# A change to a kernel

A Trainium2 kernel in Tile. Each change is traced through the code before it is run; then its result is given, and at the end why.

## The inputs

From the reference program:

~~~python
D_MODEL = 1024
BATCH = 1
SEQ = 2048
DEPTH = 1
CHUNK = 64
N_LEFT_CHUNKS = 8
A_HEADS = 8
A_HEAD_DIM = 64
A_WIDTH = A_HEADS * A_HEAD_DIM
REL_CLIP = 128
R_HEADS = 8
R_KEY_DIM = 64
R_VAL_DIM = 128
R_QK_WIDTH = R_HEADS * R_KEY_DIM
R_V_WIDTH = R_HEADS * R_VAL_DIM
ROPE_BASE = 10000.0
NORM_EPS = 1e-6
GN_EPS = 1e-5
NEG_INF = -1e30
IN_SPLITS = (A_WIDTH, A_WIDTH, A_WIDTH, A_WIDTH, R_QK_WIDTH, R_QK_WIDTH, R_V_WIDTH, R_V_WIDTH, D_MODEL, D_MODEL)
IN_WIDTH = 4 * A_WIDTH + 2 * R_QK_WIDTH + 2 * R_V_WIDTH + 2 * D_MODEL
kernel_name = "hybrid_chunk_attn_retention_gated"
_drawn_inputs = setup_inputs
def setup_inputs(seed: int = 0) -> dict:
    key = jax.random.key(seed)
    ks = jax.random.split(key, 10)
    x = jax.random.normal(ks[0], (BATCH, SEQ, D_MODEL), jnp.float32)
    norm_gain = 1.0 + 0.01 * jax.random.normal(ks[1], (DEPTH, D_MODEL), jnp.float32)
    w_in = jax.random.normal(ks[2], (DEPTH, D_MODEL, IN_WIDTH), jnp.float32) * D_MODEL ** -0.5
    rel_bias = 0.5 * jax.random.normal(ks[3], (DEPTH, A_HEADS, 2 * REL_CLIP + 1), jnp.float32)
    gn_gain = 1.0 + 0.01 * jax.random.normal(ks[4], (DEPTH, R_V_WIDTH), jnp.float32)
    w_out_attn = jax.random.normal(ks[5], (DEPTH, A_WIDTH, D_MODEL), jnp.float32) * A_WIDTH ** -0.5
    w_out_ret = jax.random.normal(ks[6], (DEPTH, R_V_WIDTH, D_MODEL), jnp.float32) * R_V_WIDTH ** -0.5
    w_out = jax.random.normal(ks[7], (DEPTH, D_MODEL, D_MODEL), jnp.float32) * D_MODEL ** -0.5
    final_gain = 1.0 + 0.01 * jax.random.normal(ks[8], (D_MODEL,), jnp.float32)
    return {"x": x, "norm_gain": norm_gain, "w_in": w_in, "rel_bias": rel_bias,
            "gn_gain": gn_gain, "w_out_attn": w_out_attn, "w_out_ret": w_out_ret,
            "w_out": w_out, "final_gain": final_gain}
def setup_inputs(seed=0):
    import zlib
    import numpy as np
    out = dict(_drawn_inputs(seed))
    spreads = {}
    factors = {'norm_gain': 7.951, 'rel_bias': 5.108, 'gn_gain': 8.0, 'final_gain': 5.996}
    for name, (base, spread) in spreads.items():
        noise = np.random.default_rng([zlib.crc32(name.encode()), seed]).standard_normal(out[name].shape)
        drawn = base * np.exp(spread * noise) if base else spread * noise
        out[name] = __import__('jax').numpy.asarray(drawn.astype(out[name].dtype))
    for name, factor in factors.items():
        out[name] = (out[name] * factor).astype(out[name].dtype)
    return out
~~~

## The kernel

This version passes the check below. Parts that the changes do not touch are left out, as marked.

~~~python
from collections import deque
from contextlib import ExitStack
import numpy as np
import concourse.bass as bass
import concourse.tile as tile
from concourse import mybir
from concourse._compat import with_exitstack
from concourse.masks import make_identity
F32 = mybir.dt.float32
F32R = mybir.dt.float32r
BF16 = mybir.dt.bfloat16
I32 = mybir.dt.int32
# ... lines 13 to 17 left out
P = 128
SEQ = 2048
DM = 1024
CHUNK = 64
HEADS = 8
HD = 64
DV = 128
B = 512
NB = SEQ // B
T = 256
WIN = 640
ROPE_BASE = 10000.0
NORM_EPS = 1e-6
GN_EPS = 1e-5
MASK = 1e30
RSQRT_MAGIC = 1597463007.0
C_QA, C_KA, C_VA, C_GA = 0, 512, 1024, 1536
C_QR, C_KR, C_VR, C_GR = 2048, 2560, 3072, 4096
C_MA, C_MR = 5120, 6144
ORDERS = {"p": (0, 4, 1, 2, 3, 5, 6), "g": (0, 1, 3, 2, 4, 5, 6)}
ORDERS["h"] = (0, 5, 1, 2, 4, 3, 6)
ORDERS["f"] = LAST = (0, 3, 1, 2, 4, 5, 6)
ORDERS["s"], ORDERS["o"], ORDERS["l"] = (0, 4, 3, 1, 2, 5, 6), (0, 4, 1, 2, 3, 5, 6), (0, 4, 1, 2, 5, 6, 3)
AHEAD = 3
PARTS = 8
RAWS = 3
# ... lines 44 to 50 stand in the diff
PR_BUFS = 4
ATT_FILLS = (1.0, 1.0)
PV_LAG = 3
RET_FILLS = (1.9, 2.2)
# ... lines 55 to 60 stand in the diff
ONE = 31
@with_exitstack
def hybrid_kernel(
    ctx: ExitStack,
    tc: tile.TileContext,
    x: bass.AP,
    norm_gain: bass.AP,
    w_in: bass.AP,
    rel_rev: bass.AP,
    gn_gain: bass.AP,
    w_out_attn: bass.AP,
    w_out_ret: bass.AP,
    w_out: bass.AP,
    final_gain: bass.AP,
    rot_k: bass.AP,
    rot_q: bass.AP,
    dmask: bass.AP,
    kdecay: bass.AP,
    onehot: bass.AP,
    out: bass.AP,
):
    nc = tc.nc
    gammas = [1.0 - 2.0 ** (-5.0 - h) for h in range(HEADS)]
    const = ctx.enter_context(tc.tile_pool(name="const", bufs=1))
    res = ctx.enter_context(tc.tile_pool(name="res", bufs=1))
    wp = ctx.enter_context(tc.tile_pool(name="wp", bufs=1))
    small = ctx.enter_context(tc.tile_pool(name="small", bufs=4))
    ps_acc = ctx.enter_context(tc.tile_pool(name="ps_acc", bufs=4, space=PSUM))
    dram = ctx.enter_context(tc.tile_pool(name="dram", bufs=1, space=DRAM))
    phase = [None]
    epool, xpool = [None], [None]
# ... lines 92 to 95 left out
    def C(name, dt=F32):
        return wp.tile([P, 512], dt, tag="c", bufs=CS, name=name)
    def E(name, dt=F32, shape=(P, 512)):
        return epool[0].tile(list(shape), dt, tag="e", name=name)
    def TR(name):
        return xpool[0].tile([P, 512], F32, tag="tr", name=name)
    def D(name, shape, dt=F32):
        return dram.tile(list(shape), dt, name=name)
    def open_phase(name, e_bufs, tr_bufs=0):
        st = ExitStack()
        phase[0] = st
        epool[0] = st.enter_context(tc.tile_pool(name=f"e_{name}", bufs=e_bufs, reuse_waits="tile"))
        if tr_bufs:
            xpool[0] = st.enter_context(
                tc.tile_pool(name=f"tr_{name}", bufs=tr_bufs, space=PSUM, reuse_waits="tile")
# ... lines 111 to 157 left out
    def rsqrt(v, y, tmp, hv):
# ... lines 159 to 163 left out
        if v.shape[-1] == 1:
# ... lines 165 to 168 left out
        for _ in range(3):
# ... lines 170 to 172 left out
    def split(dst_h, dst_l, src, eng=None):
        act.copy(dst_h, src)
        (eng or dve).tensor_tensor(dst_l, src, r32(dst_h), ALU.subtract)
    PRODUCTS = [(0, "b11", "x"), (4, "t2", "y"), (5, "t3", "v"), (1, "b21", "x"),
                (3, "t1", "z"), (2, "t4", "w"), (6, "b22", "z")]
# ... lines 178 to 187 left out
    def later(n, fn):
        order[0] += 1
        deferred.append((steps[0] + n, order[0], fn, free[0]))
        deferred.sort(key=lambda e: e[:2])
    def emit(at=0):
        _, _, fn, was = deferred.pop(at)
# ... lines 194 to 196 left out
    def put(lag, dst, src):
        later(lag, lambda: dma(dst, src))
    def soon(n, fn):
        later(n, fn) if ahead[0] else fn()
    def flush():
        while at := [n for n, e in enumerate(deferred) if not e[3]]:
            emit(at[0])
    class Chunk:
        def __init__(self, job, c):
            self.job, self.c = job, c
            self.raw, self.parts, self.b = None, {}, None
            self.ps, self.started, self.done, self.got = {}, set(), set(), {}
        def load(self, js=None):
            self.raw = self.raw or []
            for j in range(self.job.kh) if js is None else js:
                raw = wp.tile([P, 4, T], F32, tag="raw", bufs=RAWS, name=f"raw_{self.job.name}_{self.c}_{j}")
                (dma if self.job.resident else act.dma_start)(raw, self.job.stream(self.c, j))
                self.raw.append(raw)
        def half(self, j, c):
            if self.job.paired[self.c]:
                return self.raw[j].rearrange("p k (i h c) -> p k h i c", i=4, h=2)[:, :, c]
            return self.raw[j][:, :, c * P:(c + 1) * P]
        def shaped(self, t):
            return t.rearrange("p k (i c) -> p k i c", i=4) if self.job.paired[self.c] else t
        def make(self, key, src, eng):
            name = f"{self.job.name}_{self.c}_{key}"
            ws = [wp.tile([P, 4, P], F32R, tag="p", bufs=PARTS, name=f"w{i}_{name}") for i in "hl"]
            wh, wl = (self.shaped(w) for w in ws)
            act.copy(wh, src)
            soon(LO_LAG if strict[0] else 0, lambda: eng.tensor_tensor(wl, src, r32(wh), ALU.subtract))
# ... lines 227 to 242 left out
    SUMS_OF = (("t1", "b12", "b11"), ("t2", "b22", "t1"), ("t3", "b12", "b22"), ("t4", "b21", "t2"))
    SUM_AT = {
        "p": {0: ("t1", "t2"), 4: ("t3",), 3: ("t4",)},
        "g": {0: ("t1", "t2"), 2: ("t3",), 6: ("t4",)},
        "f": {0: ("t1", "t2"), 2: ("t3",), 6: ("t4",)},
        "first": {0: ("t1",), 3: ("t2",), 2: ("t3",), 5: ("t4",)},
        "second": {1: ("t1", "t2"), 2: ("t3",), 5: ("t4",)},
        "s": {0: ("t1",), 3: ("t2",), 1: ("t3",), 2: ("t4",)},
        "o": {0: ("t1", "t2"), 4: ("t3",), 3: ("t4",)},
        "l": {0: ("t1", "t2"), 4: ("t3",), 2: ("t4",)},
        "h": {0: ("t1", "t2", "t3"), 5: ("t4",)},
        "loose": {0: ("t1", "t2", "t3"), 3: ("t4",)},
    }
    class Strassen(Chunk):
# ... lines 257 to 259 left out
        def sum(self, dst, one, two, ring=None):
            b = self.b
            if dst in b:
                return
            name = f"{dst}_{self.job.name}_{self.c}"
            t = wp.tile([P, 4, P], F32, tag="t", bufs=SUMS, name=name) if ring is None else \
                ring(name).rearrange("p (k c) -> p k c", k=4)
            b[dst] = self.shaped(t)
            pool.tensor_tensor(b[dst], b[one], b[two], ALU.subtract)
        def before(self):
# ... lines 270 to 272 left out
            for k, q in enumerate(((1, 1), (1, 0), (0, 1), (0, 0)) if last else ((0, 0), (1, 1), (1, 0), (0, 1))):
                later(1 + 3 * k, lambda q=q: load(q))
        def sums(self, n):
            if self.b is None and len(self.raw or ()) == 2:
                self.b = {f"b{j + 1}{c + 1}": self.half(j, c) for j in range(2) for c in range(2)}
            for s in SUMS_OF:
                if s[0] in SUM_AT[self.job.orders[self.c] if strict[0] else "loose"].get(n, ()):
                    early = (self.c >= self.job.front or self.c == 0 and s[0] != "t4") and (
                        self.job.orders[self.c] != "h" or s[0] != "t3")
                    self.sum(*s, None if early else E)
        def prepare(self, n):
            self.sums(n)
            for s in SUMS_OF:
                if s[0] == PRODUCTS[n][1]:
                    self.sum(*s)
            late = pool if n in self.job.lo_pool else dve
            self.make(n, self.b[PRODUCTS[n][1]], late)
# ... lines 290 to 297 left out
        def gather(self, n):
# ... lines 299 to 305 left out
            elif n == 1:
                dve.tensor_tensor(self.u2, ps["y"], self.u2, ALU.add)
            elif n == 2:
                self.u3 = C(f"u3_{name}")
                dve.tensor_tensor(self.u3, ps["v"], self.u2, ALU.add)
            elif n == 3:
                self.epilogue(0, 0, ps["x"], True)
            elif n == 6:
                dve.tensor_tensor(self.u2, ps["z"], self.u2, ALU.add)
                self.epilogue(0, 1, self.u2, False)
            if n in (2, 4) and {2, 4} <= done:
                c22 = C(f"c22_{name}")
                dve.tensor_tensor(c22, ps["z"], self.u3, ALU.add)
                self.epilogue(1, 1, c22, False)
            if n in (2, 4, 5) and {2, 4, 5} <= done:
                dve.tensor_tensor(self.u3, ps["w"], self.u3, ALU.add)
                self.epilogue(1, 0, self.u3, False)
    class Side(Strassen):
        def __init__(self, job, c, a):
            super().__init__(job, c)
            self.a, self.tag = a, f"_{a}"
        def bank(self, name):
            if name not in self.ps:
                self.ps[name] = ACC(f"ps_{self.job.name}_{self.c}_{name}_{self.a}")
            return self.ps[name]
        def epilogue(self, i, j, src, ps):
            self.job.epilogue(self.c, i, j, src, ps, self.a)
    class Rows(Strassen):
        def __init__(self, job, c):
            super().__init__(job, c)
            self.sides = [Side(job, c, a) for a in range(2)]
# ... lines 337 to 386 stand in the diff
            wh, wl = (
                wp.tile([P, 4, P], F32R, tag="p", bufs=PARTS, name=f"w{i}_{name}")
                .rearrange("p k c -> p (k c)").rearrange("p (k c) -> p k c", k=2)
                for i in "hl"
            )
# ... lines 392 to 397 stand in the diff
            wh, wl = self.parts.pop(at)
            for side in self.sides:
                o = side.bank(bank)
                first = bank not in side.started and kk == 0
                for k in range(2):
                    for t in range(2):
                        tok = slice((2 * side.a + t) * P, (2 * side.a + t + 1) * P)
                        rh, rl = (R[m][i][:, 2 * kk + k, tok] for i in range(2))
                        for q, (r, w) in enumerate(((rh, wh), (rh, wl), (rl, wh))):
                            pe.matmul(
                                o[:, t * T:(t + 1) * T], r, w[:, k, :],
                                start=first and k + t + q == 0, stop=kk == 1 and k + t + q == 4,
                                skip_group_check=True,
                            )
                    if k == 0:
                        yield True
                if kk:
                    side.started.add(bank)
                    side.gather(n)
                if side.a == 0:
                    yield True
    class Plain(Chunk):
        def at(self, n):
            kh = self.job.kh
            return n // (2 * kh), n // kh % 2, n % kh
        def prepare(self, n):
            c, i, j = self.at(n)
            if i == 0:
                self.make((c, j), self.half(j, c), dve)
# ... lines 427 to 437 left out
    class Front(Chunk):
        def prepare(self, n):
# ... lines 440 to 446 left out
            dve.tensor_tensor(ws[1], src, r32(ws[0]), ALU.subtract)
# ... lines 448 to 454 left out
    class Job:
        def __init__(self, name, n, stream, epilogue, lo_pool=(), kh=2, resident=None, before=None, front=0, rows=()):
# ... lines 457 to 459 left out
            self.when = 0 if not resident else 2 * (kh - 1)
            self.lead = 1 if not resident else kh
            kind = lambda c: Plain if resident else Front if name == "p0" and c < front else \
                Rows if c in rows else Strassen
            self.chunks = [kind(c)(self, c) for c in range(n)]
            per = range(4 * kh) if resident else ORDERS[name[0]]
# ... lines 466 to 476 left out
            seq = [(c, k) for c in range(front, n) for k in (
                per if resident else ORDERS[self.orders[c]] if c not in rows else
                [(m, kk) for m in ORDERS["g"] for kk in range(2)])]
            if front:
                seq[:0] = [(c, n) for n in LAST for c in range(front)] if name == "p1" else [
                    (c, (i, j, h)) for i in range(2) for j in range(2) for c in range(front) for h in range(2)
                ]
                if name == "p1":
                    seq[1], seq[2] = seq[2], seq[1]
            self.seq = [(self.chunks[c], n) for c, n in seq]
            self.size = 4 * len(self.seq)
    ready = [0]
    seq = []
    def prime(n):
        while ready[0] < min(n, len(seq)):
            _, ch, k = seq[ready[0]]
            ch.prepare(k)
            ready[0] += 1
            if ahead[0] and strict[0] and ready[0] + 1 < len(seq):
                _, ch, k = seq[ready[0] + 1]
                if isinstance(ch, Strassen):
                    ch.sums(k)
    def dense(jobs):
        chunks = [ch for job in jobs for ch in job.chunks]
        following = dict(zip(chunks, chunks[1:]))
        starts = [k for k, (job, ch, n) in enumerate(seq) if isinstance(ch, Plain) and ch.at(n)[2] == 0]
        count, begins = {}, {}
# ... lines 504 to 510 stand in the diff
                sooner.pop(begins[ch] - lead)
        two_.raw, three.raw = [], []
        at = begins[one]
        sooner[at - 9], sooner[at - 6] = (one, [0]), (one, [1])
        first_out = jobs[-1].chunks[0]
        at = begins[first_out]
        for lead in RAW_LEADS:
            sooner.pop(at - lead)
        sooner[at - 8], sooner[at - 5] = (first_out, [0]), (first_out, [1])
        operands = {begins[ch] - 2: ch for ch in begins if ch.job.before}
        for at, (job, ch, n) in enumerate(seq):
            free[0] = job.name[0] == "g"
            count[ch] = count.get(ch, 0) + 1
            if at in sooner:
# ... lines 525 to 531 stand in the diff
                _, ch2, n2 = seq[starts.pop(0)]
                ch2.before(n2)
            if at in operands:
                operands[at].before()
            for _ in ch.product(n):
                yield True
                free[0] = job.name[0] == "g"
            for fn in hooks.get((job.name, ch.c, n), ()):
                fn()
            yield True
    def step():
        steps[0] += 1
        while deferred and deferred[0][0] <= steps[0]:
            emit()
        going = next(stream[0], None) is not None
        free[0] = False
        while deferred and not going:
            emit()
        return going
    def fill(n):
        credit[0] += n
        while credit[0] >= 1.0 and steps[0] < limit[0] and step():
            credit[0] -= 1.0
        credit[0] = min(credit[0], 1.0)
    def run_to(n):
        while steps[0] < n and step():
            pass
# ... lines 559 to 566 left out
    def start_up():
        nc.scalar.dma_start(ng, norm_gain.rearrange("o (k p) -> p (o k)", p=P))
        act.mul(ng, ng, DM ** 0.5)
        ch = jobs[0].chunks[:2]
        xa, xb = ([[E(f"x{i}_{t}_{f}") for f in range(2)] for t in range(4)] for i in "ab")
        junks = [C(f"junk_{k}") for k in range(2)]
        raws = [wp.tile([P, 4, T], F32, tag="raw", bufs=RAWS, name=f"raw_f{n}") for n in range(3)]
        for c in jobs[0].chunks[:3]:
            c.raw = []
        left, right = slice(0, P), slice(P, T)
        ch[0].b = {"b11": raws[0][:, :, left], "b12": raws[0][:, :, right],
                   "b21": raws[1][:, :, left], "b22": raws[1][:, :, right]}
        ch[1].b = {"b11": raws[2][:, :, left], "b12": raws[2][:, :, right]}
# ... lines 580 to 582 left out
        def quarter(c, key):
            j, h = int(key[1]) - 1, int(key[2]) - 1
            dma(ch[c].b[key], w_cols(w_in, jobs[0].cols[c], 2, j)[:, :, h * P:(h + 1) * P])
        ss = {i: small.tile([P, 4, 2], F32, tag="ss", bufs=2, name=f"ss_{i}") for i in "ab"}
        nn = {i: [small.tile([P, 4], F32, tag=f"n{v}", bufs=2, name=f"n{v}_{i}") for v in range(4)] for i in "ab"}
        def squares(xs, i, t, on_dve=False):
            for f in range(2):
                junk = junks[on_dve].bitcast(BF16)[:, 512 * f:512 * f + 512]
                if on_dve:
                    dve.tensor_tensor_reduce(
                        junk, xs[t][f], xs[t][f], 1.0, 0.0, ALU.mult, ALU.add, ss[i][:, t, f:f + 1]
                    )
                else:
                    act.activation(junk, xs[t][f], AF.Square, accum_out=ss[i][:, t, f:f + 1])
        def chain(i, t0, t1):
            deviation(ss[i][:, t0:t1], *(n[:, t0:t1] for n in nn[i]))
        def scale(xs, i, t, f, on_act=False):
            r = nn[i][0][:, t:t + 1]
            if on_act:
                act.mul(xs[t][f], xs[t][f], r)
            else:
                dve.tensor_scalar(xs[t][f], xs[t][f], r, None, ALU.mult)
        def turn(ps, k, xs, f, ts=range(4)):
            for t in ts:
                pe.transpose(ps[:, t * P:(t + 1) * P], xs[t][f][:, k * P:(k + 1) * P], ident)
        def hi(m, k, ps, g):
            act.activation(R[m][0][:, k, :], ps, AF.Copy, scale=ng[:, g:g + 1])
        def lo(m, k, ps, g):
# ... lines 611 to 618 stand in the diff
            quarter(c, "b11")
            quarter(c, "b12")
        rows(xb, B, 0)
        rows(xb, B, 1)
        for c in range(2):
            quarter(c, "b21")
            quarter(c, "b22")
            rows(xb, B, 2 + c)
        ps = [TR(f"pa0_{k}") for k in range(4)]
        for t0 in (0, 2):
            for t in (t0, t0 + 1):
                squares(xa, "a", t)
            if t0:
                prime(1)
            chain("a", t0, t0 + 2)
            for t in (t0, t0 + 1):
                scale(xa, "a", t, 0, t == 3)
            for k in range(4):
                turn(ps[k], k, xa, 0, (t0, t0 + 1))
            if not t0:
                for t in (0, 1):
                    scale(xa, "a", t, 1)
        squares(xb, "b", 0)
# ... lines 642 to 649 left out
        a11 = [E(f"a11_{k}") for k in range(4)]
        for k in range(4):
            act.activation(a11[k], ps[k], AF.Copy, scale=ng[:, k:k + 1])
# ... lines 653 to 657 left out
        squares(xb, "b", 2, True)
        squares(xb, "b", 3)
        chain("b", 0, 4)
        for k in range(4):
            hi(1, k, ps[k], 4 + k)
            lo(1, k, ps[k], 4 + k)
        prime(6)
        a12 = [E(f"a12_{k}") for k in range(4)]
        run_to(16)
        for f in (0, 1):
            for t in range(4):
                scale(xb, "b", t, f, t % 2)
        prime(8)
        for k in range(4):
            act.activation(a12[k], ps[k], AF.Copy, scale=ng[:, 4 + k:5 + k])
        run_to(24)
        ps = [TR(f"p21_{k}") for k in range(4)]
        for k in range(4):
            turn(ps[k], k, xb, 0)
        for k in range(4):
            hi(6, k, ps[k], k)
            lo(6, k, ps[k], k)
            if k == 1:
# ... lines 681 to 687 stand in the diff
        run_to(36)
        ps = [TR(f"p22_{k}") for k in range(4)]
        for k in range(4):
            turn(ps[k], k, xb, 1)
        for k in range(4):
# ... lines 693 to 699 stand in the diff
        for k in range(4):
            dve.scalar_tensor_tensor(s1[k], ps[k], ng[:, 4 + k:5 + k], a21[k], ALU.mult, ALU.add)
            to_parts(4, k, s2[k])
        run_to(52)
        prime(17)
        for k in range(4):
            to_parts(5, k, s3[k])
        run_to(56)
        prime(18)
        for k in range(2):
            to_parts(6, k, s4[k])
        run_to(60)
        for k in range(2, 4):
            to_parts(6, k, s4[k])
        run_to(64)
        prime(19)
        for k in range(4):
            to_parts(3, k, s1[k])
    def second_half(at):
        ss = small.tile([P, 8, 2], F32, tag="ss8", bufs=1, name="ss8")
        rs = small.tile([P, 8], F32, tag="rs8", bufs=1, name="rs8")
        def norm(t):
            xs = [E(f"xn_{t}_{f}") for f in range(2)]
# ... lines 723 to 728 left out
        def chain():
            tiny = TR("tiny")
            y = tiny[:, 0:8]
            tmp, v = (small.tile([P, 8], F32, tag=f"{n}8", bufs=1, name=f"{n}8") for n in "tv")
# ... lines 733 to 736 left out
        def piece(k):
            tiles = {}
            def fetch(i, f):
                a = tiles[i, f] = E(f"xs_{k}_{i}_{f}", shape=(P, 4, P))
# ... lines 741 to 757 left out
            def first():
                s1 = tiles["s1"] = E(f"s1_{k}")
                pool.tensor_tensor(s1, tiles[1, 0], tiles[1, 1], ALU.add)
                store(2, tiles[1, 1], 2)
                store(3, s1, 4)
            def second():
                a11 = tiles[0, 0]
                s2 = tiles["s2"] = E(f"s2_{k}")
                dve.tensor_tensor(s2, tiles["s1"], a11, ALU.subtract)
                dve.tensor_tensor(tiles[1, 0], tiles[1, 0], a11, ALU.subtract)
                store(0, a11, 2)
                store(4, s2, 4)
                store(5, tiles[1, 0], 4)
            def third():
                a12 = tiles[0, 1]
                s4 = E(f"s4_{k}")
                pool.tensor_tensor(s4, a12, tiles["s2"], ALU.subtract)
                store(1, a12, 2)
                store(6, s4, 4)
# ... lines 777 to 785 left out
    def refill(m, k, src, lag, low=None):
# ... lines 787 to 789 left out
        later(lag + 2, lambda: (low or dve).tensor_tensor(wl, r32(wl), r32(wh), ALU.subtract))
    def reload(n):
        m, at = PRODUCTS[n][0], LAST.index(n)
# ... lines 793 to 795 left out
    def w_cols(w, col, n, j):
        rows = w.shape[1] // n
        return w[0, rows * j:rows * j + rows, col:col + T].rearrange("(k p) f -> p k f", p=P)
    def w_stream(w, cols, n=2):
        def stream(c, j):
            return w_cols(w, cols[c], n, j)
# ... lines 802 to 804 left out
    def two(name, shape=(P, 512)):
        return [E(f"{n}_{name}", F32R, shape) for n in "hl"]
    def ep_qa(cc, b, j, src, ps):
        p = 2 * cc + j
        def go():
            qh, ql = two(f"qa_{b}_{p}")
            act.mul(qh, src, -0.125)
            def rest():
                dve.scalar_tensor_tensor(ql, src, -0.125, r32(qh), ALU.mult, ALU.subtract)
# ... lines 814 to 817 left out
    def ep_ka(cc, b, j, src, ps):
        p = 2 * cc + j
        def go():
            kh, kl = two(f"ka_{b}_{p}")
            act.copy(kh, src)
            def rest():
                dve.tensor_tensor(kl, src, r32(kh), ALU.subtract)
# ... lines 825 to 835 left out
    def ep_va(cc, b, j, src, ps, a):
        parts = src.rearrange("p (t q u d) -> p q u t d", t=2, q=2, u=2)
        vt = []
        def high(q):
            vt.append(E(f"vat_{b}_{a}_{j}_{q}", F32R, (P, 2, 2, P)))
            act.copy(vt[q][:, :, :, 0:HD], parts[:, q])
        def low(q):
            dve.tensor_tensor(vt[q][:, :, :, HD:P], parts[:, q], r32(vt[q][:, :, :, 0:HD]), ALU.subtract)
            for u in range(2):
                dst = vascr[4 * j + 2 * q + u][b][:, T * a:T * a + T]
                put(PUT, r32(dst), r32(vt[q][:, u]).rearrange("p t c -> p (t c)"))
# ... lines 847 to 853 left out
        for t, src in zip(tables[kind, cc, b], two_):
            dma(t, src[:, b * B:(b + 1) * B])
    firsts = {}
    def ep_rotated(kind):
        def epilogue(cc, b, j, src, ps):
# ... lines 859 to 866 left out
            ts = [E(f"t{n}_{nm}") for n in range(2)]
            def cross(n):
                dve.tensor_tensor(ts[n], xs[1 - n], s, ALU.mult)
            def own(n):
                dve.tensor_tensor(xs[n], xs[n], c, ALU.mult)
            def both(n):
                dve.tensor_tensor(xs[n], xs[n], ts[n], ALU.add if n else ALU.subtract)
            late = 0 if b % 2 else ROT_LATE
            for n in range(2):
                later(late + 1 + n, lambda n=n: cross(n))
                later(late + 3 + 2 * n, lambda n=n: own(n))
                later(late + 4 + 2 * n, lambda n=n: both(n))
            (keys if kind == "k" else queries)(cc, b, xs, nm, late)
        return epilogue
    def parted(xs, nm, at, eng, dst):
        ws = {}
        def high(n):
            ws[n] = two(f"{nm}_{n}")
            act.copy(ws[n][0], xs[n])
        def low(n):
            eng.tensor_tensor(ws[n][1], xs[n], r32(ws[n][0]), ALU.subtract)
            for i in range(2):
                put(PUT, dst(i, n), halves(ws[n][i]))
# ... lines 890 to 892 left out
    def queries(cc, b, xs, nm, late):
        parted(xs, nm, late + 9, dve, lambda i, h: r32(qrscr[cc][b][:, :, :, h, i]).rearrange("u i c t -> (i c) u t"))
    def keys(cc, b, xs, nm, late):
        parted(xs, nm, late + 9, pool, lambda i, h: r32(krscr[cc][b][:, i, :, :, h]).rearrange("u i c t -> (i c) u t"))
        def turn(u):
# ... lines 898 to 904 left out
            def high(n):
                kt.append(E(f"kdt_{nm}_{u}_{n}", F32R, (P, 2, 2, P)))
                act.copy(kt[n][:, :, :, 0:HD], pk[:, 2 * n:2 * n + 2])
            def low(n):
                dve.tensor_tensor(
                    kt[n][:, :, :, HD:P], pk[:, 2 * n:2 * n + 2], r32(kt[n][:, :, :, 0:HD]), ALU.subtract
# ... lines 911 to 915 left out
        for u in range(2):
            later(late + 15 + 4 * u, lambda u=u: turn(u))
    def ep_vr(cc, b, j, src, ps, a):
# ... lines 919 to 922 left out
        def centred():
            sm = small.tile([P, 4], F32, tag="vsum", name=f"vsum_{nm}")
            vv.append(E(f"vrt_{nm}", shape=(P, 4, DV)))
# ... lines 926 to 929 left out
        def high():
            vv.extend(two(f"vr_{nm}", (P, 4, DV)))
            act.copy(vv[1], vv[0])
        def low():
            pool.tensor_tensor(vv[2], vv[0], r32(vv[1]), ALU.subtract)
# ... lines 935 to 940 left out
    def ep_gate(dst, silu):
        def epilogue(cc, b, j, src, ps):
# ... lines 943 to 952 left out
            put(8, dst[2 * cc + j][b], g)
        return epilogue
    def projection(name, s, kinds, lo_pool=(), front=0):
        rows = [c for c, (col, _, _) in enumerate(kinds) if col in (C_VA, C_VR)]
        cols = [col + (2 * T if c in rows else T) * cc for c, (col, _, cc) in enumerate(kinds)]
        def epilogue(c, i, j, src, ps, *a):
            kinds[c][1](kinds[c][2], 2 * s + i, j, src, ps, *a)
        for c, (col, _, cc) in enumerate(kinds):
# ... lines 961 to 964 left out
        job = Job(name, len(kinds), w_stream(w_in, cols), epilogue, lo_pool, front=front, rows=rows)
        job.cols = cols
        job.paired = [col in (C_KR, C_QR) for col, _, _ in kinds]
# ... lines 968 to 981 left out
    def finish_yr(h, b, m, lead, hold=0):
# ... lines 983 to 988 left out
        later(lead, gated)
        later(lead + 2, lambda: pool.tensor_tensor(a, a, r, ALU.mult))
        if m is None:
            put(lead + 8, yrscr[h], a)
            return
        wh, wl = (w[:, h % 4, :] for w in R[m])
        at = max(lead + 5, hold - steps[0])
        later(at, lambda: act.copy(wh, a))
        later(at + 2, lambda: dve.tensor_tensor(wl, a, r32(wh), ALU.subtract))
# ... lines 998 to 1028 left out
    def fill_wo(k):
# ... lines 1030 to 1034 left out
        s2, s3, s4 = (E(f"ws{n}_{k}") for n in (2, 3, 4))
        wo[4, k], wo[5, k], wo[2, k], wo[6, k] = s2, s3, a[1, 1], s4
        def place(m, t, eng):
            later(1, lambda: act.copy(R[m][0][:, k, :], t))
            later(3, lambda: eng.tensor_tensor(R[m][1][:, k, :], t, r32(R[m][0][:, k, :]), ALU.subtract))
        def sums():
            dve.tensor_tensor(s3, a[1, 0], a[0, 0], ALU.subtract)
            place(0, a[0, 0], pool)
            dve.tensor_tensor(s2, s3, a[1, 1], ALU.add)
        def rest():
            pool.tensor_tensor(s4, a[0, 1], s2, ALU.subtract)
# ... lines 1046 to 1048 left out
        later(10, sums)
        later(13, rest)
    def place_wo(m, first, every):
        for k in range(4):
            def low(k=k):
                eng = pool if k == 2 else dve
                eng.tensor_tensor(R[m][1][:, k, :], wo[m, k], r32(R[m][0][:, k, :]), ALU.subtract)
# ... lines 1056 to 1069 left out
    def ep_out(c, i, j, src, ps):
        t = 2 * c + j
        xr, fg = jobs[-1].chunks[c].got.pop((i, j))
        if c not in rows_out:
            rows_out[c] = ({}, small.tile([P, 2, 2], F32, tag="fs", bufs=3, name=f"fs_{c}"))
        tiles, fs = rows_out[c]
# ... lines 1076 to 1085 left out
        def finish():
            if not tiny:
                tiny.append(TR("tiny"))
            y = tiny[0][:, 0:2]
            r, tmp, v = (small.tile([P, 2], F32, tag=f"f{n}", bufs=2, name=f"f{n}_{c}") for n in "rtv")
# ... lines 1091 to 1098 left out
            def scaled(j, f):
# ... lines 1100 to 1104 left out
                dst = out[0, (2 * c + j) * P:(2 * c + j + 1) * P, 512 * f:512 * f + 512]
                if last and not f:
                    act.dma_start(dst, a)
                else:
                    put(4, dst, a)
# ... lines 1110 to 1116 left out
    def attention(s, sbp, ps_wide):
# ... lines 1118 to 1128 left out
        def load_q(h, b, un):
            q = E(f"qa_{h}_{b}_{un}", F32R, (P, 2, T))
            rows = qascr[h // 2][b][64 * (h % 2):64 * (h % 2) + 64, un]
            for half in range(2):
                dma(r32(q[64 * half:64 * half + 64]), r32(rows))
# ... lines 1134 to 1137 left out
        def load_bias(h):
            row = escr[h]
            bt = sbp.tile([P, WIN], F32, tag="bt", bufs=2, name=f"bt_{h}")
# ... lines 1141 to 1155 left out
        def soft(h, b, un, a):
# ... lines 1157 to 1175 left out
            pr = sbp.tile([P, WIN], F32, tag="pr", bufs=PR_BUFS, name=f"pr_{nm}")
# ... lines 1177 to 1192 left out
        def weighted(h, b, un, pr2):
# ... lines 1194 to 1197 left out
            for gr in range(nk // 2):
                js = [2 * gr + 1, 2 * gr] if gr in (0, nk // 2 - 1) else [2 * gr, 2 * gr + 1]
                tp = ACC(f"tp_{h}_{b}_{un}_{gr}")
                ok, none, parts = [], [], []
                for n, j in enumerate(js):
                    for a in range(2):
                        c = (2 * n + a) * P
                        if lo[a] <= j < hi[a]:
# ... lines 1206 to 1208 left out
                            ok.append(c)
                        else:
                            none.append(c)
                c0, c1 = ok[0], ok[-1] + P
                assert c1 - c0 == len(ok) * P
                def part(which, gr=gr, tp=tp, none=none, parts=parts, c0=c0, c1=c1):
                    t = E(f"pt{which}_{h}_{b}_{un}_{gr}", F32R)
                    parts.append(t)
# ... lines 1217 to 1220 left out
                    else:
                        dve.tensor_tensor(t[:, c0:c1], tp[:, c0:c1], r32(parts[0][:, c0:c1]), ALU.subtract)
                def product(gr=gr, js=js, parts=parts):
                    for n, j in enumerate(js):
                        k = 2 * un + j if b > 0 else j + 4
                        v4 = vts[h, b - 1 + k // 4][:, k % 4, :]
                        for i, t in enumerate(parts):
# ... lines 1228 to 1254 left out
        for m in range(len(units) + 1):
            if m < len(units):
                h, b, un = units[m]
                if m + 1 < len(units):
                    h2, b2, un2 = units[m + 1]
                    load_q(h2, b2, un2)
                    if un2 == 0:
                        if s and b2 == 2:
                            load_k(h2, 1)
                        load_k(h2, b2)
# ... lines 1265 to 1276 left out
                prs[m].append(soft(h, b, un, 1))
# ... lines 1278 to 1282 left out
    def retention(s, ps_ret):
        RET_FILL = RET_FILLS[s]
        ssq = ps_ret.tile([32, 512], F32, tag="ssq", bufs=1, name="ssq")
        state = epool[0].tile([HD, 2, DV], F32, tag="state", bufs=1, name="state")
        sstks = {}
        todo = [(p, st) for p in range(4) for st in range(4 * s, 4 * s + 4)]
        tiles, values, dms = {}, {}, {}
        begun = [False]
        def load_scored(p, st):
# ... lines 1292 to 1301 left out
            for i in range(2):
                q = E(f"qr_{nm}_{i}", F32R, (P, 2, T))
                for half in range(2):
                    dma(
                        r32(q[64 * half:64 * half + 64]),
                        r32(qrscr[cc][b][un, 2 * (p % 2) + i]).rearrange("c h n t -> (c h) n t"),
                    )
                qs.append(q)
            tiles[p, st] = ks, qs
        def load_valued(p, st):
# ... lines 1312 to 1316 left out
            for t in range(2):
                v = E(f"vr_{nm}_{t}", F32R, (P, 2, 2, DV))
                dma(r32(v), r32(vrscr[p][b][:, 2 * un + t]))
                vs.append(v)
            values[p, st] = vs, kd.rearrange("p i (t c) -> p i t c", t=2)
        def load_state(p, st):
            if st == 4:
                dma(state.rearrange("p i c -> p (i c)"), stscr[p])
                sstk = epool[0].tile([P, 2, DV], F32R, tag="sstk", bufs=2, name=f"sstk_{p}_{st}")
                dma(r32(sstk).rearrange("p i c -> p (i c)"), r32(skscr[p]))
                sstks[p, 4] = sstk
        def load_mask(p, i):
            dms.setdefault(p, []).append(E(f"dm_{p}_{i}")[:, 0:T + P])
            dma(dms[p][i], dmask[2 * p + i])
        def scores(p, st, i):
            nm = f"{p}_{st}_{i}"
            ks, qs = tiles[p, st]
            sp = ps_ret.tile([P, 512], F32, tag="sr", bufs=2, name=f"sr_{nm}")[:, 0:T + P]
            for kk in range(2):
                o = sp[:, kk * T:T + kk * P]
                kcol = ks[:, i, kk * P:(kk + 1) * P]
                pe.matmul(o, kcol, qs[i][:, 0, kk * P:], start=True, stop=False)
                pe.matmul(o, kcol, qs[i][:, 1, kk * P:], start=False, stop=True)
# ... lines 1340 to 1344 left out
            def high(sm):
                got.append(E(f"sh_{nm}", F32R)[:, 0:T + P])
                act.copy(got[0], sm)
                later(2, lambda: low(sm))
            def low(sm):
                got.append(E(f"sl_{nm}", F32R)[:, 0:T + P])
                pool.tensor_tensor(got[1], sm, r32(got[0]), ALU.subtract)
            later(1, masked)
            return got
        def update(p, st):
            vs, kd = values[p, st]
            kv = ACC(f"kv_{p}_{st}")
            for i in range(2):
                for kk in range(2):
                    pe.matmul(
                        kv[:, i * 256:(i + 1) * 256], kd[:, i, kk, :], vs[kk][:, :, i, :],
                        start=(kk == 0), stop=(kk == 1),
                    )
            kvv = kv.rearrange("p (i c) -> p i c", i=2)
            def added():
                if st == 0:
                    dve.tensor_copy(state, kvv[0:64, :, 0:DV])
                for i in range(2 if st else 0):
                    dve.scalar_tensor_tensor(
                        state[:, i, :], state[:, i, :], float(gammas[2 * p + i] ** T), kvv[0:64, i, 0:DV],
                        ALU.mult, ALU.add,
                    )
                dve.tensor_tensor(state, kvv[0:64, :, DV:2 * DV], state, ALU.add)
                dve.tensor_tensor(state, kvv[64:128, :, 0:DV], state, ALU.add)
                dve.tensor_tensor(state, kvv[64:128, :, DV:2 * DV], state, ALU.add)
                sstk = epool[0].tile([P, 2, DV], F32R, tag="sstk", bufs=2, name=f"sstk_{p}_{st}")
                sstks[p, st + 1] = sstk
                if st == 3:
                    put(2, stscr[p], state.rearrange("p i c -> p (i c)"))
                later(3, lambda: high(sstk))
            def high(sstk):
                act.copy(sstk[0:64], state)
                later(1, lambda: low(sstk))
            def low(sstk):
                dve.tensor_tensor(sstk[64:128], state, r32(sstk[0:64]), ALU.subtract)
                if st == 3:
                    put(3, r32(skscr[p]), r32(sstk).rearrange("p i c -> p (i c)"))
            later(1, added)
# ... lines 1388 to 1390 left out
        def output(p, st, i, parts, ops):
# ... lines 1392 to 1399 left out
            for kk in range(2):
                vh, vl = (vs[kk][:, n, i, :] for n in range(2))
                c = slice(kk * T, T + kk * P)
                ok = o[:, kk * P:]
                for n, (v, t) in enumerate(((vh, sh), (vh, sl), (vl, sh))):
                    pe.matmul(ok, v, t[:, c], start=(st == 0 and kk == 0 and n == 0), stop=(n == 2),
                              skip_group_check=bool(kk))
        def evacuate(p, st, ops):
# ... lines 1408 to 1421 left out
            def high(o2):
                got.append(E(f"o2h_{nm}", F32R))
                act.copy(got[0], o2)
                later(2, lambda: low(o2))
            def low(o2):
                got.append(E(f"o2l_{nm}", F32R))
                pool.tensor_tensor(got[1], o2, r32(got[0]), ALU.subtract)
            later(1, out_)
            def sums():
                sure(lambda: len(got) == 2)
                for i in range(2):
                    r = 8 * b + 2 * p + i
                    for n, t in enumerate(got):
                        pe.matmul(
                            ssq[:, un * T:(un + 1) * T], ohr[:, ONE - r:ONE - r + 32],
                            t[:, i * T:(i + 1) * T],
                            start=not begun[0], stop=(p == 3 and st == 4 * s + 3 and i == 1 and n == 1),
                            skip_group_check=True,
                        )
                        begun[0] = True
            return sums
# ... lines 1443 to 1449 left out
        items = [(p, st, i) for p, st in todo for i in range(2)]
        fill(13)
        parts = {items[0]: scores(*items[0])}
        fill(RET_FILL)
        parts[items[1]] = scores(*items[1])
        fill(RET_FILL * 2)
        for n, (p, st, i) in enumerate(items):
            m = n // 2
            if i == 0:
                ops = ps_ret.tile([P, 512], F32, tag="o", bufs=1, name=f"o_{p}_{st}")
                if st < 7:
                    update(p, st)
# ... lines 1462 to 1470 left out
            if n + 2 < len(items):
                parts[items[n + 2]] = scores(*items[n + 2])
# ... lines 1473 to 1485 left out
        for _ in range(3):
# ... lines 1487 to 1491 left out
        chain.append(lambda: dma(rsscr[s], y))
        for n, fn in enumerate(chain):
            later(1 + n, fn)
        fill(len(chain))
    st = open_phase("proj0", E_PROJ, 4)
# ... lines 1497 to 1504 left out
    for s in range(2):
        jobs.append(Job(f"ba{s}", 4, w_stream(w_out_attn, [T * c for c in range(4)], 1), ep_ba(s),
                        kh=1, resident=RYA[s], before=before_ba(s)))
    for s in range(2):
        jobs.append(Job(f"br{s}", 4, w_stream(w_out_ret, [T * c for c in range(4)]), ep_br(s),
                        resident=RYR[s], before=before_br(s)))
    jobs.append(Job("out", 8, mx_stream, ep_out, (2, 5), before=before_out))
    end, at = {}, 0
# ... lines 1513 to 1515 left out
    def hook(name, c, n, fn):
        hooks.setdefault((name, c, n), []).append(fn)
# ... lines 1518 to 1531 left out
    seq.extend((job, ch, n) for job in jobs for ch, n in job.seq)
    for j in (jobs[0], jobs[2]):
        for i in range(2):
            hook(j.name, i, 1 if j is jobs[2] else (0, 1, 1), lambda j=j, i=i: j.chunks[2].load([i]))
    start_up()
    ahead[0] = AHEAD
    def tables_():
        oh = E("oh", shape=(P, NOH))
        ext = E("ext", shape=(HEADS, 257))
        row = E("row", shape=(HEADS, 511))
# ... lines 1542 to 1553 left out
    def heads(s):
        st = open_phase(f"att{s}", E_ATT)
        with tc.tile_pool(name=f"sbp{s}", bufs=1, reuse_waits="tile") as sbp:
            with tc.tile_pool(name=f"ps_wide{s}", bufs=1, space=PSUM, reuse_waits="tile") as ps_wide:
# ... lines 1558 to 1561 left out
        with tc.tile_pool(name=f"ps_ret{s}", bufs=1, space=PSUM, reuse_waits="tile") as ps_ret:
# ... lines 1563 to 1573 left out
    st = open_phase("proj1", E_PROJ, 4)
    ch = jobs[2].chunks[1]
    ch.b = {}
    for key in ("b11", "b12", "b21", "b22"):
        ch.b[key] = E(f"{key}_p1", shape=(P, 4, P))
        j, h = int(key[1]) - 1, int(key[2]) - 1
        dma(ch.b[key], w_cols(w_in, jobs[2].cols[1], 2, j)[:, :, h * P:(h + 1) * P])
# ... lines 1581 to 1592 left out
    for s, (first, every, of) in enumerate((YR_0, YR_1)):
        for n, (i, h) in enumerate((i, h) for i in range(1 - s, 2) for h in range(HEADS)):
# ... lines 1595 to 1599 left out
    while step():
        pass
    st.close()
def _constants():
    half = HD // 2
    inv = np.power(np.float32(ROPE_BASE), -np.arange(half, dtype=np.float32) / np.float32(half))
# ... lines 1606 to 1612 left out
    gq, gk = (np.repeat(g.reshape(2, 4, 1, SEQ), half, axis=2).reshape(2, P, SEQ) for g in (gq, gk))
# ... lines 1614 to 1628 left out
_INS = ["x", "norm_gain", "w_in", "rel_rev", "gn_gain", "w_out_attn", "w_out_ret", "w_out",
        "final_gain", "rot_k", "rot_q", "dmask", "kdecay", "onehot"]
def kernel(**inputs):
    import concourse.bacc as bacc
    from concourse.bass_utils import run_bass_kernel_spmd
    given = {k: np.asarray(v) for k, v in inputs.items()}
    given["rel_rev"] = given.pop("rel_bias")[0, :, ::-1]
    given.update(_constants())
    nc = bacc.Bacc("TRN2", target_bir_lowering=False, num_devices=1)
    arrays, args = {}, []
    for name in _INS:
        a = np.ascontiguousarray(given[name])
        arrays[f"in_{name}_dram"] = a
        args.append(
            nc.dram_tensor(f"in_{name}_dram", a.shape, mybir.dt.from_np(a.dtype), kind="ExternalInput").ap()
        )
    args.append(nc.dram_tensor("out_0_dram", (1, SEQ, DM), F32, kind="ExternalOutput").ap())
# ... lines 1646 to 1649 left out
~~~

## The check

Each version is built for the chip and then run in the instruction-level simulator with its race detector on. The run must end, and the outputs must be finite and agree with the reference within bounds. A version can fail by a data race, a semaphore race, a deadlock, NaN or inf, wrong values, a read of memory that it has not written, or a refusal by the build. The simulator fills memory that was never written with NaN and refuses most reads of bytes that still belong to an earlier tile. Tile gives a tile its slot at its first write; tiles of one tag take their slots in the order in which the code first writes them, while other ready work may be reordered; a deadlock over slots is found when the kernel is built.

## Change 1, to the kernel above

~~~diff
--- before.py
+++ after.py
@@ -44,7 +44,7 @@
 SUMS = 3
 LO_LAG = 4
 CS = 6
-E_PROJ = 23
+E_PROJ = 19
 E_ATT = 16
 E_RET = 22
 E_MRG = 23
@@ -55,6 +55,7 @@
 ROT_LATE = 10
 PUT = 6
 RAW_LEADS = (9, 8)
+ROW_LEADS = (8, 7, 6, 5)
 TR_LATER = 16
 YR_0 = (2, 10, 1)
 YR_1 = (102, 15, 2)
@@ -337,50 +338,30 @@
             self.b = {}
         def load(self, js=None):
             self.raw = self.raw or []
-            for j in range(2) if js is None else js:
-                for h in range(2):
-                    src = w_cols(w_in, self.job.cols[self.c] + T * h, 2, j)
-                    name = f"raw_{self.job.name}_{self.c}_{j}{h}"
-                    if j == 0:
-                        raw = wp.tile([P, 4, T], F32, tag="raw", bufs=RAWS, name=name)
-                        act.dma_start(raw, src)
-                        bs = [raw[:, 2 * kk:2 * kk + 2] for kk in range(2)]
-                    else:
-                        bs = [E(f"{name}_{kk}", shape=(P, 2, T)) for kk in range(2)]
-                        for kk in range(2):
-                            act.dma_start(bs[kk], src[:, 2 * kk:2 * kk + 2])
-                    self.b[f"b{j + 1}{h + 1}"] = bs
-                self.raw.append(j)
-        def made(self, dst, one, two, into=None):
-            if dst in self.b:
-                return
-            name = f"{dst}_{self.job.name}_{self.c}"
-            if into:
-                ts = self.b[into]
-            elif dst == "t1":
-                ts = [
-                    wp.tile([P, 4, P], F32, tag="t", bufs=SUMS, name=f"{name}_{kk}")
-                    .rearrange("p k c -> p (k c)").rearrange("p (k c) -> p k c", k=2)
-                    for kk in range(2)
-                ]
+            for j in range(4) if js is None else js:
+                k, h = ((0, 1), (0, 0), (1, 1), (1, 0))[j]
+                name = f"raw_{self.job.name}_{self.c}_{k}{h}"
+                if k:
+                    raw = epool[0].tile([P, 4, T], F32, tag="late", bufs=2, name=name)
+                else:
+                    raw = wp.tile([P, 4, T], F32, tag="raw", bufs=RAWS, name=name)
+                act.dma_start(raw, w_cols(w_in, self.job.cols[self.c] + T * h, 2, k))
+                self.b[f"b{k + 1}{h + 1}"] = [raw[:, 2 * kk:2 * kk + 2] for kk in range(2)]
+                self.raw.append(raw)
+        SUMS_AFTER = {1: ("t1", "t2", 0), 2: ("t1", "t2", 1), 3: ("t3", 0), 4: ("t3", 1), 6: ("t4", 0), 7: ("t4", 1)}
+        def made(self, dst, kk):
+            one, two = {s[0]: s[1:] for s in SUMS_OF}[dst]
+            into = {"t1": "b11", "t3": "b12", "t4": "b21"}
+            if dst == "t2":
+                t = wp.tile([P, 4, P], F32, tag="t", bufs=SUMS, name=f"t2_{self.job.name}_{self.c}_{kk}")
+                t = t.rearrange("p k c -> p (k c)").rearrange("p (k c) -> p k c", k=2)
             else:
-                ts = [E(f"{name}_{kk}", shape=(P, 2, T)) for kk in range(2)]
-            for kk in range(2):
-                pool.tensor_tensor(ts[kk], self.b[one][kk], self.b[two][kk], ALU.subtract)
-            self.b[dst] = ts
+                t = self.b[into[dst]][kk]
+            pool.tensor_tensor(t, self.b[one][kk], self.b[two][kk], ALU.subtract)
+            self.b.setdefault(dst, []).append(t)
         def sums(self, at):
-            n, kk = at
-            if kk:
-                return
-            if n == 0:
-                self.made("t1", "b12", "b11")
-                self.made("t2", "b22", "t1")
-            elif n == 3:
-                self.made("t3", "b12", "b22", "b12")
-            elif n == 4:
-                self.made("t4", "b21", "t2", "b21")
+            pass
         def prepare(self, at):
-            self.sums(at)
             n, kk = at
             src = self.b[PRODUCTS[n][1]][kk]
             name = f"{self.job.name}_{self.c}_{n}_{kk}"
@@ -392,6 +373,9 @@
             act.copy(wh, src)
             soon(LO_LAG, lambda: dve.tensor_tensor(wl, src, r32(wh), ALU.subtract))
             self.parts[at] = wh, wl
+            *dsts, half = self.SUMS_AFTER.get(2 * ORDERS["g"].index(n) + kk, (0,))
+            for dst in dsts:
+                self.made(dst, half)
         def product(self, at):
             n, kk = at
             m, _, bank = PRODUCTS[n]
@@ -504,7 +488,8 @@
         for at, (job, ch, n) in enumerate(seq):
             if isinstance(ch, Strassen):
                 begins.setdefault(ch, at)
-        sooner = {at - lead: (ch, [j]) for ch, at in begins.items() for j, lead in enumerate(RAW_LEADS)}
+        sooner = {at - lead: (ch, [j]) for ch, at in begins.items()
+                  for j, lead in enumerate(ROW_LEADS if isinstance(ch, Rows) else RAW_LEADS)}
         one, two_, three = jobs[2].chunks[:3]
         for ch in (one, two_, three):
             for lead in RAW_LEADS:
@@ -525,7 +510,7 @@
                 ch2, js = sooner[at]
                 if ch2.raw is None or js[0]:
                     len(ch2.raw or ()) == js[0] and ch2.load(js)
-            if count[ch] == job.when + 1 and ch in following and following[ch].raw is None:
+            if count[ch] == job.when + 1 and ch in following and following[ch].raw is None and not isinstance(ch, Rows):
                 following[ch].load()
             prime(at + ahead[0] + 1)
             while starts and starts[0] <= at + job.lead:
@@ -611,8 +596,8 @@
             dve.scalar_tensor_tensor(
                 R[m][1][:, k, :], ps, ng[:, g:g + 1], r32(R[m][0][:, k, :]), ALU.mult, ALU.subtract
             )
-        for i in range(2):
-            ch[1].b[f"b2{i + 1}"] = E(f"b2{i + 1}", shape=(P, 4, P))
+        lower = epool[0].tile([P, 4, T], F32, tag="late", bufs=2, name="lower")
+        ch[1].b.update({"b21": lower[:, :, left], "b22": lower[:, :, right]})
         for t in range(4):
             rows(xa, 0, t)
         for c in range(2):
@@ -681,7 +666,7 @@
                 run_to(28)
         run_to(32)
         a21 = [E(f"a21_{k}") for k in range(4)]
-        s3 = [E(f"s3_{k}") for k in range(4)]
+        s3 = a11
         for k in range(4):
             act.activation(a21[k], ps[k], AF.Copy, scale=ng[:, k:k + 1])
             dve.scalar_tensor_tensor(s3[k], ps[k], ng[:, k:k + 1], a11[k], ALU.mult, ALU.subtract)
@@ -693,7 +678,7 @@
             hi(2, k, ps[k], 4 + k)
             lo(2, k, ps[k], 4 + k)
         run_to(48)
-        s2, s1, s4 = a11, a21, a12
+        s2, s1, s4 = [E(f"s2_{k}") for k in range(4)], a21, a12
         for k in range(4):
             dve.scalar_tensor_tensor(s2[k], ps[k], ng[:, 4 + k:5 + k], s3[k], ALU.mult, ALU.add)
             pool.tensor_tensor(s4[k], a12[k], s2[k], ALU.subtract)
~~~

### Trace

1. Hunks in order.
 - `E_PROJ` goes from 23 to 19 slots of tag "e" in both projection phases.
 - New `ROW_LEADS = (8, 7, 6, 5)`.
 - `Rows.load` makes four loads, b12, b11, b22, b21: the first two in tag "raw" (3 slots), the last two in a new tag "late" (2 slots of [P, 4, T] in the E pool). `made` works per half: t1 into b11, t3 into b12, t4 into b21, t2 in tag "t" (3 slots). `sums` becomes `pass`.
 - `prepare` ends with the sums of `SUMS_AFTER`.
 - `sooner` uses `ROW_LEADS` for Rows. The early `following` load is skipped when the current chunk is Rows.
 - Start-up: chunk 1's b21 and b22 become halves of "lower" (tag "late").
 - `s3 = a11`; `s2` gets four fresh E tiles.

2. Space. An E slot is 512 * 4 = 2048 bytes per partition, so the cut of four frees 8192. A "late" slot is 4 * 256 * 4 = 4096 bytes, and two take 8192. The phase total is unchanged. Tags "raw", "t" and "p" keep their counts. No growth.

3. Load keys. Can two chunks claim one key of `sooner`? Strassen chunks cover 7 positions and Rows 14. With a chunk beginning at b, Strassen keys are b-9, b-8 and Rows keys b-8 to b-5. Rows at b+7 after Strassen gives b-1 to b+2; Strassen at b+14 after Rows gives b+5, b+6; Rows after Rows gives b+6 to b+9. None meet. The interleaved pair of p1 begins two apart, giving -9, -8 and -7, -6. The guard `len(ch2.raw or ()) == js[0]` holds for 0, 1, 2, 3, since each load appends one entry. With `js` None, `range(4)` loads all.

4. The pops. `sooner.pop(begins[ch] - lead)` uses `RAW_LEADS` for the first three chunks of jobs[2]. A Rows chunk there would have no key b-9, and the hooks would load it only with [0] and [1]. Chunks 0 and 1 are the front. The list that fixes chunk 2's kind is left out, so this remains a residual doubt.

5. Is everything loaded before use? `prime(at + ahead[0] + 1)` with AHEAD 3 prepares index at+3, so a Rows chunk's first half is prepared at b-3. Loads come at b-8 to b-5. The look-ahead call `ch.sums(k)` does nothing for Rows. With the `following` load gone after Rows, a Strassen successor loads at its begin minus 9 and 8, before its sums at begin minus 4. A resident chunk has no such key, but Rows occur only in projection jobs and the resident jobs are appended after those, behind other work. The job list between is partly left out.

6. Sums by hand. ORDERS["g"] is (0, 1, 3, 2, 4, 5, 6), so positions hold b11 (0, 1), t2 (2, 3), b21 (4, 5), t3 (6, 7), t1 (8, 9), t4 (10, 11), b22 (12, 13).
 - After 1: t1[0], t2[0]. After 2: t1[1], t2[1]. t2[0] is used at 2 and t2[1] at 3, each made one position before.
 - After 3 and 4: t3 halves, used at 6, 7. Both halves of b12 were read by t1 at 1 and 2.
 - After 6 and 7: t4 halves, used at 10, 11; t2 and b21 exist.
 `setdefault(dst, []).append(t)` gets half 0 first, so the indices agree. The default `(0,)` gives no destinations at other positions. Subtractions are b12-b11, b22-t1, b12-b22, b21-t2, as before.

7. Does an in-place sum overwrite what a delayed low part still reads? `soon(LO_LAG, ...)` reads `src` four steps later. One Rows position takes side 0 `k == 0`, side 0 end, side 1 `k == 0`, then dense's own yield: 4 steps. `self.size = 4 * len(self.seq)` gives the same length for the other kinds. b11[0] prepared at step S has its low due at S+4. `step()` raises `steps[0]`, emits due entries, and only then calls `next(stream[0], None)`, which prepares position 1 and writes t1[0]. The read is recorded first, by exactly one ordering inside `step`. Position 2: b11[1]'s low is emitted before t1[1]. b21[0], prepared at 4, has its low at 5 and its overwrite at 6; b21[1] has its low at 6 and its overwrite at 7. This margin is zero steps for b11 but sound. Tile then orders the GpSimd write after the VectorE read.

8. Operands. The sums run on GpSimd with SBUF F32 operands only, shape [P, 2, 256]: `raw[:, 2 * kk:2 * kk + 2]` and the re-viewed t2 agree. t1's output equals its second input exactly, t3's and t4's equal their first, element for element. The Trainium skill's warning about overlapping operands concerns partial overlap in VectorE's two-port modes; these coincide exactly and run on GpSimd.

9. "raw" ring. Rows holds b12 and b11. b12's last read is the low of position 7, prepared at b+4 and emitted at b+5; b11's is that of position 9, at b+7. A successor's raws at b+5, b+6 take the third slot and then b12's. The releases depend only on the current chunk, so no cycle.

10. "late" ring. b22 is last read at position 13 (prepared b+10, low b+11), t4 in b21 at position 11 (low b+9). A directly following Rows chunk asks at b+8 and b+9. Its DMA may wait, while the old chunk's copies and subtractions are ready without it. b22' is needed at b+12, b21' at b+15. Could the waiting DMA stand before those copies on the ACT queue? The slot is granted only when free and other ready work may go first, so no closed wait. "lower" belongs to chunk 1, read out before position 16.

11. "t" ring. Rows takes two tiles at b-2 and b-1, released by t4 at b+4. Earlier holders are the preceding chunk's sums, whose readers do not need these. The successor begins its sums near b+10.

12. Start-up E slots. Eight xa and eight xb tiles make 16; a11's fourth tile needs a release, and `xa[*][0]` is finished by `turn` beforehand. a12 follows xa's other half, counted 8 + 4 + 4 at worst. At a21: xb second half 4, a11 4, a12 4, a21 4, total 16 of 19, the front epilogues' tiles not counted. After step 48: s3, a12, a21, s2 total 16, leaving three. Front epilogues such as `two(...)` take two each and release through their own DMA, needing no later E tile. It progresses.

13. Aliasing s3 with a11. The loop reads `a11[k]` as second input and writes the same bytes as s3. Afterwards s2 reads s3, s4 reads s2, s1 reads a21; no printed line needs the old a11. s2 no longer overwrites s3's memory, so `to_parts(5, k, s3[k])` at 52 still finds s3. A few lines between are left out.

14. Steady E demand. Rows formerly drew four load tiles and two t2 tiles from E and now draws none. Rotated chains hold `xs` and the tables pending later allocations; `ts` release by ready VectorE work. The spacing of `piece` fetches is partly left out.

15. Weighing. No certain fault appears. The riskiest access is t1 written over b11 while its low part is deferred by `LO_LAG`; `while deferred and deferred[0][0] <= steps[0]: emit()` ahead of the stream's next step closes it. Remaining risks are a slot cycle with 19 E tiles and chunk 2's kind. The forecast is that the check is passed.

Verdict before the run: it passes the check (chance of passing: 79 in 100).

### Result

The version passed the check. It also gave the right result on a Trainium2 chip.

## Why change 1 passed

A near version deadlocked:

~~~text
DeadlockException: Deadlock detected!
Tile raw_p0_4_1_1232 (needed by I-1233, InstDMACopy from kernel.py::120) is waiting for a slot of tag 'raw' of pool 'wp' (bufs=3); all of that tag's slots are held by raw_p0_3_00_1040, raw_p0_3_01_1006, raw_p0_4_0_1230.
If the tiles on a line above must be live at the same time, raise bufs= for their tag or give some of them another tag.
  line 1631, in kernel: with tile.TileContext(nc) as tc:
~~~

From that version to this one:

~~~diff
--- before.py
+++ after.py
@@ -511,5 +511,5 @@
                 if ch2.raw is None or js[0]:
                     len(ch2.raw or ()) == js[0] and ch2.load(js)
-            if count[ch] == job.when + 1 and ch in following and following[ch].raw is None:
+            if count[ch] == job.when + 1 and ch in following and following[ch].raw is None and not isinstance(ch, Rows):
                 following[ch].load()
             prime(at + ahead[0] + 1)
~~~

The easiest place to break was tag "raw" with its 3 slots around a `Rows` chunk. Such a chunk keeps b12 and b11 in two of them, because t3 and t1 are written in place there. A `Strassen` successor begins 14 positions after the `Rows` chunk's begin b.

In the near version `count[ch] == job.when + 1` held at position b, since `when` is 0, and `following[ch].load()` asked for both raws at once. `raw_p0_4_0_1230` took the third slot. `raw_p0_4_1_1232` needed one of `raw_p0_3_01_1006` or `raw_p0_3_00_1040`, whose later reads the code had not yet issued. The message names exactly these holders.

`and not isinstance(ch, Rows)` leaves the loading to `sooner`, at b+5 and b+6. The last b12 operand, position 7, is prepared at b+4 and its low part emitted at b+5. The second request, at b+6, therefore comes after every read of b12 in the code. The first takes the spare slot.

That the `act.dma_start` wait blocks the later ACT copies of the `Rows` chunk is likely; the message prints only the slot holders. The deciding rule, that a tile whose slot cannot be freed is a build deadlock, comes from the message.

The trace in hindsight. The forecast was right. Step 9 decided it, with correct positions b+5 and b+6. Its reason, "The releases depend only on the current chunk, so no cycle", is false as a proof: the near version's holders were also the current chunk's, and it deadlocked. What matters is that b12's last read, at b+5, precedes the request at b+6. Step 5 saw the early load go but not its purpose. Its "before its sums at begin minus 4" is off by one: `prime(at + ahead[0] + 1)` leaves `ready[0]` at `at` + 4 and then looks at `seq[ready[0] + 1]`, so the sums come at begin minus 5, still after the loads at minus 9 and 8. Step 10, "other ready work may go first, so no closed wait", is false as a general closure: the near version's load waited and deadlocked. Step 13, "s2 no longer overwrites s3's memory", is false: formerly `s2` was `a11`, and `s3` had its own tiles. Steps 4, 5, 13 and 14 leaned on left-out lines; the pass settles the doubts about chunk 2 and 19 E slots.

To carry over. When a change keeps loaded tiles alive longer by writing sums into them, list every path that loads the next chunk into that ring, and check that each request for an occupied slot comes after the holder's last read in code order.
